# A change to a kernel

A Trainium2 kernel in Tile. Each change is traced through the code before it is run; then its result is given, and at the end why.

## The inputs

From the reference program:

~~~python
D_MODEL = 2048
BATCH = 1
SEQ = 256
DEPTH = 2
N_A_LAYERS = DEPTH // 2
N_B_LAYERS = DEPTH - N_A_LAYERS
EPS = 1e-6
SSM_EXPAND = 2
D_INNER = SSM_EXPAND * D_MODEL
SSM_HEAD_DIM = 64
SSM_HEADS = D_INNER // SSM_HEAD_DIM
SSM_GROUPS = 8
SSM_HEADS_PER_GROUP = SSM_HEADS // SSM_GROUPS
D_STATE = 128
CONV_WIDTH = 4
SSD_CHUNK = 128
D_BC = SSM_GROUPS * D_STATE
D_XBC = D_INNER + 2 * D_BC
D_IN_PROJ = D_INNER + D_XBC + SSM_HEADS
ATT_HEAD_DIM = 128
ATT_HEADS = D_MODEL // ATT_HEAD_DIM
D_ATT = ATT_HEADS * ATT_HEAD_DIM
Q_BLOCK = 128
FFN_MULT_OF = 256
D_FF = -(-8 * D_MODEL // (3 * FFN_MULT_OF)) * FFN_MULT_OF
kernel_name = 'yoco_mamba2_fox_hybrid'
_drawn_inputs = setup_inputs
def setup_inputs(seed: int = 0) -> dict:
    key = jax.random.key(seed)
    ks = jax.random.split(key, 24)
    f32 = jnp.float32
    def nrm(k, shape, scale):
        return jax.random.normal(k, shape, f32) * scale
    def gain(k, shape):
        return 1.0 + 0.02 * jax.random.normal(k, shape, f32)
    x = nrm(ks[0], (BATCH, SEQ, D_MODEL), 1.0)
    a_norm_w = gain(ks[1], (N_A_LAYERS, D_MODEL))
    a_in_proj = nrm(ks[2], (N_A_LAYERS, D_MODEL, D_IN_PROJ), D_MODEL ** -0.5)
    a_conv_w = nrm(ks[3], (N_A_LAYERS, CONV_WIDTH, D_XBC), CONV_WIDTH ** -0.5)
    a_conv_b = nrm(ks[4], (N_A_LAYERS, D_XBC), 0.02)
    dt0 = jnp.exp(jax.random.uniform(ks[5], (N_A_LAYERS, SSM_HEADS), f32, math.log(1e-3), math.log(1e-1)))
    a_dt_bias = dt0 + jnp.log(-jnp.expm1(-dt0))
    a_A_log = jnp.log(jax.random.uniform(ks[6], (N_A_LAYERS, SSM_HEADS), f32, 1.0, 16.0))
    a_D = 1.0 + 0.1 * jax.random.normal(ks[7], (N_A_LAYERS, SSM_HEADS), f32)
    a_gnorm_w = gain(ks[8], (N_A_LAYERS, D_INNER))
    a_out_proj = nrm(ks[9], (N_A_LAYERS, D_INNER, D_MODEL), D_INNER ** -0.5)
    kv_norm_w = gain(ks[10], (D_MODEL,))
    w_kvf = nrm(ks[11], (D_MODEL, 2 * D_ATT + ATT_HEADS), D_MODEL ** -0.5)
    b_f = jax.random.uniform(ks[12], (ATT_HEADS,), f32, 1.0, 4.0)
    k_norm_w = gain(ks[13], (ATT_HEAD_DIM,))
    b_norm_w = gain(ks[14], (N_B_LAYERS, D_MODEL))
    w_q = nrm(ks[15], (N_B_LAYERS, D_MODEL, D_ATT), D_MODEL ** -0.5)
    q_norm_w = gain(ks[16], (N_B_LAYERS, ATT_HEAD_DIM))
    w_o = nrm(ks[17], (N_B_LAYERS, D_ATT, D_MODEL), D_ATT ** -0.5)
    ffn_norm_w = gain(ks[18], (DEPTH, D_MODEL))
    w_gate_up = nrm(ks[19], (DEPTH, D_MODEL, 2 * D_FF), D_MODEL ** -0.5)
    w_down = nrm(ks[20], (DEPTH, D_FF, D_MODEL), D_FF ** -0.5)
    return {'x': x, 'a_norm_w': a_norm_w, 'a_in_proj': a_in_proj, 'a_conv_w': a_conv_w,
            'a_conv_b': a_conv_b, 'a_dt_bias': a_dt_bias, 'a_A_log': a_A_log, 'a_D': a_D,
            'a_gnorm_w': a_gnorm_w, 'a_out_proj': a_out_proj, 'kv_norm_w': kv_norm_w,
            'w_kvf': w_kvf, 'b_f': b_f, 'k_norm_w': k_norm_w, 'b_norm_w': b_norm_w,
            'w_q': w_q, 'q_norm_w': q_norm_w, 'w_o': w_o, 'ffn_norm_w': ffn_norm_w,
            'w_gate_up': w_gate_up, 'w_down': w_down}
def setup_inputs(seed=0):
    import zlib
    import numpy as np
    out = dict(_drawn_inputs(seed))
    spreads = {}
    factors = {'a_gnorm_w': 3.396,
     'kv_norm_w': 8.0,
     'k_norm_w': 8.0,
     'b_norm_w': 8.0,
     'q_norm_w': 8.0,
     'ffn_norm_w': 3.52}
    for name, (base, spread) in spreads.items():
        noise = np.random.default_rng([zlib.crc32(name.encode()), seed]).standard_normal(out[name].shape)
        drawn = base * np.exp(spread * noise) if base else spread * noise
        out[name] = jnp.asarray(drawn.astype(out[name].dtype))
    for name, factor in factors.items():
        out[name] = (out[name] * factor).astype(out[name].dtype)
    return out
~~~

## The kernel

This version passes the check below. Parts that the changes do not touch are left out, as marked.

~~~python
from collections import deque
from contextlib import ExitStack
import concourse.bass as bass
import concourse.tile as tile
from concourse import mybir
from concourse.masks import make_identity, make_upper_triangular
from concourse._compat import with_exitstack
F32 = mybir.dt.float32
F32R = mybir.dt.float32r
AF = mybir.ActivationFunctionType
ALU = mybir.AluOpType
AX = mybir.AxisListType
PSUM = bass.MemoryType.PSUM
DRAM = bass.MemoryType.DRAM
P = 128
T = 256
NT = T // P
DM = 2048
KD = DM // P
NB = 512
DI = 4096
G = 8
NH = 64
HPG = NH // G
HD = 64
DFF = 5632
NFB = DFF // NB
AH = 16
EPS = 1e-6
# ... lines 30 to 41 stand in the diff
C_CW = 114
# ... lines 43 to 92 stand in the diff
        while not (t.evac if evac else t.done):
# ... lines 94 to 100 stand in the diff
class Slot:
    def __init__(self):
        self.tile, self.task = None, None
class Unit:
    def __init__(self, blk, kg, src, width, pieces):
        self.blk, self.kg, self.src, self.width, self.pieces = blk, kg, src, width, pieces
        self.raw = None
class Block:
    def __init__(self, xs, done, fills=None, wcol=None):
        self.xs, self.done, self.fills, self.wcol = xs, done, fills, wcol
        self.units, self.ps, self.task = [], None, None
@with_exitstack
def kernel_body(ctx: ExitStack, tc: tile.TileContext, xT_d, x_d, cols_d, rows_d, wdt_d, win_d,
                     wout_d, gu0_d, dn0_d, wq_d, wk_d, wf_d, wv_d, wo_d, gu1_d, dn1_d, out_d):
    nc = tc.nc
    ctx.enter_context(tc.manual_schedule())
    const = ctx.enter_context(tc.tile_pool(name="const", bufs=1))
    slots = ctx.enter_context(tc.tile_pool(name="slots", bufs=15))
    wraw = ctx.enter_context(tc.tile_pool(name="wraw", bufs=RAW))
    wspl = ctx.enter_context(tc.tile_pool(name="wspl", bufs=SPL))
    work = ctx.enter_context(tc.tile_pool(name="work", bufs=4))
    phase = ctx.enter_context(tc.tile_pool(name="phase", bufs=1))
# ... lines 123 to 130 left out
    def slot(shape, dtype=F32, name="sl"):
        return slots.tile(shape, dtype, tag="slot", name=nm(name))
    def bank(shape):
        return mis.tile(shape, F32, tag="mis", name=nm("mis"))
    def tok(name):
        return work.tile([P, NB], F32, tag="tok", name=nm(name))
    def tiny(width, name):
        return small.tile([P, width], F32, tag=f"{name}{width}", name=nm(name))
    flow = Flow()
    spawn = flow.spawn
    def split_hi(hi, src, scal=None):
        if scal is None:
# ... lines 143 to 145 left out
    def split_lo(hi, lo, src, scal=None):
        if scal is None:
            nc.vector.tensor_tensor(out=lo, in0=src, in1=hi.bitcast(F32), op=ALU.subtract)
        else:
            nc.vector.scalar_tensor_tensor(out=lo, in0=src, scalar=scal, in1=hi.bitcast(F32),
                                           op0=ALU.mult, op1=ALU.subtract)
# ... lines 152 to 157 left out
    table = const.tile([P, 8], F32, name="table")
    nc.vector.memset(table, 0.0)
    nc.scalar.copy(out=table, in_=table)
# ... lines 161 to 172 left out
    h = const.tile([P, NT, DM], F32, name="h")
    def col(i):
        return cols[:, i:i + 1]
    blocks = []
    def wide(xs, src, done, fills=None, wcol=None):
        b = Block(xs, done, fills, wcol)
        for kg in range(len(xs)):
            b.units.append(Unit(b, kg, src[kg].rearrange("p (k n) -> p k n", n=NB), NB, [[0, 1], [2, 3]]))
        blocks.append(b)
    def narrow(xs, src, width, done, wcol=None):
        b = Block(xs, done, None, wcol)
        b.units.append(Unit(b, 0, src, width, [list(range(KT * len(xs)))]))
        blocks.append(b)
    def slot_of(s):
        flow.finish(s.task)
        return s.tile
    def load(u, apart=False, before=None):
        n = sum(len(p) for p in u.pieces)
        u.raw = wraw.tile([P, n, u.width], F32, tag="wraw", name=nm("wraw"))
        for ks in u.pieces if apart else [range(n)]:
            if before is not None:
                before(ks)
# ... lines 195 to 200 stand in the diff
        wcol = u.blk.wcol
        if wcol is None:
            split(hi, lo, raw)
        elif u.width == NB:
            for i, k in enumerate(ks):
                split(hi[:, i, :], lo[:, i, :], raw[:, i, :], col(wcol + u.kg * KT + k))
        else:
            nc.vector.tensor_tensor(out=raw, in0=raw, in1=cols[:, wcol:wcol + n].unsqueeze(2).to_broadcast([P, n, u.width]),
                                    op=ALU.mult)
            split(hi, lo, raw)
        return hi, lo
    def stream(pre_load, pre_split):
        pieces = [(u, ks) for b in blocks for u in b.units for ks in u.pieces]
        units = [u for b in blocks for u in b.units]
        parts = {}
        loaded = [0]
        def load_to(n):
            while loaded[0] < min(n, len(units)):
                i = loaded[0]
                if i in pre_load:
                    pre_load[i]()
                load(units[i], i < 2, load_x0 if i == 0 else None)
                loaded[0] += 1
        def split_to(n):
            for i in range(len(parts), min(n, len(pieces))):
                u, ks = pieces[i]
                if i in pre_split:
                    pre_split[i]()
                parts[i] = split_piece(u, ks)
                if ks is u.pieces[-1]:
                    load_to(units.index(u) + 1 + RAW)
        load_to(RAW)
        split_to(SPL - 1)
        held = deque()
        for i, (u, ks) in enumerate(pieces):
            b = u.blk
            nk = KT * len(b.xs)
            split_to(i + SPL)
            hi, lo = parts[i]
            if u.width < NB:
                psT = bank([u.width, T])
                for k in ks:
                    s = slot_of(b.xs[k // KT])
                    xh, xl = s[:, 0, k % KT, :], s[:, 1, k % KT, :]
# ... lines 245 to 250 stand in the diff
                held.append(b)
                if len(held) > 2:
                    flow.finish(held.popleft().task, evac=True)
                b.ps = [acc.tile([P, u.width], F32, tag="acc", name=nm("acc")) for _ in range(NT)]
            last = u is b.units[-1] and ks is u.pieces[-1]
            order = [(j, t) for j in range(len(ks)) for t in range(NT)]
            if last:
                order = [(j, t) for t in range(NT) for j in range(len(ks))]
            for n, (j, t) in enumerate(order):
                k = u.kg * KT + ks[j]
                s = slot_of(b.xs[k // KT])
                xh = s[:, 0, k % KT, t * P:(t + 1) * P]
                xl = s[:, 1, k % KT, t * P:(t + 1) * P]
                nc.tensor.matmul(b.ps[t], lhsT=xh, rhs=hi[:, j, :], start=k == 0, stop=False)
# ... lines 265 to 270 stand in the diff
                if b.fills is not None:
                    b.fills.task = b.task
        for q in (flow.urgent, flow.mid, flow.lazy):
            while q:
                flow.finish(q[-1])
                q.popleft()
    def rsqrt_of(ss, n, width):
        ms = tiny(width, "ms")
        nc.vector.tensor_scalar(out=ms, in0=ss, scalar1=1.0 / n, scalar2=EPS, op0=ALU.mult, op1=ALU.add)
        r = tiny(width, "rs")
        nc.gpsimd.tensor_tensor(out=r, in0=ms, in1=mhalf[:, :width], op=ALU.pow)
        return r
    def sumsq(src, out1):
        nc.scalar.activation(tok("junk"), src, AF.Square, accum_out=out1)
    def to_slot(dst, src, wcol):
        s = dst.tile = slot([P, 2, KT, T], F32R, "xT")
        for half in range(2):
            ps = bank([P, 2, T])
# ... lines 289 to 298 stand in the diff
                    split_hi(s[:, 0, k, :], ps[:, f, :], col(wcol + k))
# ... lines 300 to 306 stand in the diff
    def softplus(v, n):
        tmp = tok("sp")
# ... lines 309 to 331 stand in the diff
        r = [None]
        def done(j):
            def run(ps):
# ... lines 335 to 347 stand in the diff
                    r[0] = rsqrt_of(tot, DM, NT)
            return run
        for j in range(4):
            wide(xs, w_d[j], done(j), nxt[j])
        return nxt, r
    def ffn_up(xs, r, gu_d):
        acts = [Slot() for _ in range(NFB)]
        sg = {}
        def gate(nb):
            def run(ps):
                sg[nb] = []
                for t in range(NT):
# ... lines 360 to 366 stand in the diff
                s = sg[nb]
# ... lines 368 to 376 stand in the diff
            wide(xs, gu_d[2 * nb], gate(nb))
            wide(xs, gu_d[2 * nb + 1], up(nb), acts[nb])
        return acts
    ssm = phase.tile([P, 8, NH], F32, tag="c2", name="ssm")
    dt, a_t, acum = ssm[:, 0:2, :], ssm[:, 2:4, :], ssm[:, 4:6, :]
    aneg, ea = ssm[:, 6, :], ssm[:, 7, :]
    acT_d = dram.tile([NH, T], F32, name="acT_d")
    rstd = const.tile([P, NT], F32, name="rstd")
    xs1 = [Slot() for _ in range(4)]
    xraw = [None] * 4
    def load_x(kg):
        if kg % 2 == 0:
            xraw[kg] = slot([P, 2, KT, T], F32, "xraw")
            xraw[kg + 1] = xraw[kg]
        if kg > 0:
            nc.sync.dma_start(out=xraw[kg][:, kg % 2], in_=xT_d[:, kg * KT:(kg + 1) * KT, :])
    def load_x0(ks):
        nc.sync.dma_start(out=xraw[0][:, 0, ks[0]:ks[-1] + 1], in_=xT_d[:, ks[0]:ks[-1] + 1, :])
    def split_x(kg):
        def run():
# ... lines 397 to 415 stand in the diff
                nc.tensor.matmul(ps[:, t, :], lhsT=red[:, a, t * P:(t + 1) * P], rhs=ones[:, 0:2],
                                 start=a == 0, stop=a == 1)
# ... lines 418 to 424 stand in the diff
    def dt_done(psT):
        ps = yield from turn(psT, NH)
        for t in range(NT):
# ... lines 428 to 473 stand in the diff
            for f in range(2):
# ... lines 475 to 497 stand in the diff
        def run(ps):
# ... lines 499 to 516 stand in the diff
    ssd_task = [None] * G
    def x_done(g):
        def run(ps):
            if g % 2 == 0:
                xs_pair[g // 2] = slot([P, 2, NT, NB], F32, "xs")
            xf = slot([P, 4, T], F32, "xf")
            yield from conv_block(ps, 4 * g, xf)
            spawn(x_back(g, xf), flow.mid)
# ... lines 525 to 538 stand in the diff
    def per_head(ap):
        return ap.unsqueeze(2).to_broadcast([P, HPG, HD])
    def ssd(g):
        hs = slice(g * HPG, (g + 1) * HPG)
        bt, ct = bc[0][:, g], bc[1][:, g]
# ... lines 544 to 604 stand in the diff
            zs = []
            for t in range(NT):
# ... lines 607 to 613 stand in the diff
        yield ssd_task[g]
        xg = xs_of(g)
# ... lines 616 to 631 stand in the diff
            nc.sync.dma_start(out=h[:, t], in_=x_v[:, t])
    for i in range(2):
        wide(xs1, win_d[i], bc_done(i))
    narrow(xs1, wdt_d, NH, dt_done)
    for i in range(2, 4):
        wide(xs1, win_d[i], bc_done(i))
    for g in range(G):
        wide(xs1, win_d[4 + g], x_done(g))
    for g in range(G):
        wide(xs1, win_d[12 + g], z_done(g))
    xs2, r2 = out_stage(ys, wout_d, C_F0)
    act0 = ffn_up(xs2, r2, gu0_d)
    xsq, r3 = out_stage(act0, dn0_d, None)
    qT, kT, cub, oT = [None] * 2, [None] * 2, [None] * 2, [Slot() for _ in range(4)]
    at = {}
    def qk_done(j, wc, dst):
        def run(ps):
            if dst is qT and j == 0:
                r3sq = at["r3sq"] = phase.tile([P, NT], F32, tag="r3sq", name="r3sq")
                nc.vector.tensor_tensor(out=r3sq, in0=r3[0], in1=r3[0], op=ALU.mult)
                at["r3"] = phase.tile([P, NT], F32, tag="r3", name="r3")
                nc.vector.tensor_copy(out=at["r3"], in_=r3[0])
            if j % 2 == 0:
                dst[j // 2] = slot([P, 8, T], F32, "qkT")
            rr, r3sq = at["r3"], at["r3sq"]
            sqs = []
            for t in range(NT):
# ... lines 659 to 691 stand in the diff
        return run
    def f_done(psT):
        ps = yield from turn(psT, AH)
        lf = phase.tile([P, NT, AH], F32, tag="lf", name="lf")
        cum = at["cum"] = phase.tile([P, NT, AH], F32, tag="cum", name="cum")
        for t in range(NT):
# ... lines 698 to 710 stand in the diff
        nc.tensor.matmul(pcu[:, 1, :], lhsT=triu, rhs=lf[:, 1, :], start=False, stop=True)
        pcT = bank([P, T])
# ... lines 713 to 719 stand in the diff
        cuT_d = dram.tile([AH, T], F32, name="cuT_d")
        nc.gpsimd.dma_start(out=cuT_d, in_=cuT[:AH, :T])
# ... lines 722 to 732 stand in the diff
        heads = (h0, h0 + 1)
        cm = {hh: at["cm"][:, hh % 2] for hh in heads}
        pl, mx, sm = {}, {}, {}
        for hh in heads:
            q, k, cb = qT[hh // 8][:, hh % 8], kT[hh // 8][:, hh % 8], cub[hh // 8][:, hh % 8]
            nc.vector.scalar_tensor_tensor(out=cm[hh][:, 0:P], in0=cb[:, 0:P], scalar=cum[:, 0, hh:hh + 1],
                                           in1=amask[:, 1, :], op0=ALU.subtract, op1=ALU.subtract)
            nc.vector.scalar_tensor_tensor(out=cm[hh][:, P:3 * P], in0=cb, scalar=cum[:, 1, hh:hh + 1],
                                           in1=amask.rearrange("p a s -> p (a s)"), op0=ALU.subtract, op1=ALU.subtract)
# ... lines 742 to 791 stand in the diff
            nc.tensor.matmul(po[:, 0:P], lhsT=vs[0], rhs=pT[:, 0, :], start=True, stop=True)
            nc.tensor.matmul(po[:, P:T], lhsT=vs[0], rhs=pT[:, 1, :], start=True, stop=False)
# ... lines 794 to 802 stand in the diff
        wide(xsq, wq_d[j], qk_done(j, C_QW, qT), wcol=C_BN)
    narrow(xsq, wf_d, AH, f_done, C_KV)
    for kind, j in ("k0", "v0", "k1", "v1", "k2", "k3", "v2", "v3"):
        j = int(j)
        if kind == "k":
            wide(xsq, wk_d[j], qk_done(j, C_KW, kT), wcol=C_KV)
        else:
            wide(xsq, wv_d[j], v_done(j), wcol=C_KV)
    xs4, r4 = out_stage(oT, wo_d, C_F1)
    act1 = ffn_up(xs4, r4, gu1_d)
    out_v = out_d.rearrange("(t p) d -> p t d", p=P)
    def final(j):
        def run(ps):
            cs = slice(j * NB, (j + 1) * NB)
# ... lines 817 to 823 stand in the diff
    pre_load = {i: (lambda i=i: load_x(i)) for i in range(4)}
    pre_load[5] = late_loads
    pre_load[12] = load_h
    pre_split = {0: lambda: flow.advance(split_x(0)), 1: lambda: flow.advance(xs1[0].task),
# ... lines 828 to 834 stand in the diff
        nc.tensor.matmul(warm, lhsT=ident, rhs=ident, start=True, stop=True)
    stream(pre_load, pre_split)
def _blocks(w):
    import numpy as np
    k, n = w.shape
    w = w.reshape(k // 512, KT, P, n // NB, NB)
    return np.ascontiguousarray(w.transpose(3, 0, 2, 1, 4)).reshape(n // NB, k // 512, P, KT * NB)
def _narrow(w):
    import numpy as np
    k, n = w.shape
    return np.ascontiguousarray(w.reshape(k // P, P, n).transpose(1, 0, 2))
def _cols(v):
    return v.reshape(-1, P).T
def _layout(i):
    import numpy as np
    i = {k: np.asarray(v) for k, v in i.items()}
    x = i["x"][0]
    w_in = i["a_in_proj"][0]
    z, xx, b, c, dtw = np.split(w_in, [DI, 2 * DI, 2 * DI + 1024, 2 * DI + 2048], axis=1)
    cw = np.concatenate([i["a_conv_w"][0], i["a_conv_b"]], axis=0)
    cw = cw.reshape(5, 48, P).transpose(2, 1, 0).reshape(P, 240)
    cols = np.concatenate([_cols(i["a_norm_w"][0]), _cols(i["ffn_norm_w"][0]), _cols(i["kv_norm_w"]),
# ... lines 857 to 881 left out
def kernel(**inputs):
# ... lines 883 to 885 left out
    from concourse import mybir as _mybir
    from concourse.bass_utils import run_bass_kernel_spmd as _run
    nc = _bacc.Bacc("TRN2", target_bir_lowering=False, num_devices=1, dynamic_dma_scratch_size=4096)
    arrays, args = {}, []
    for name, a in _layout(inputs).items():
        a = _np.ascontiguousarray(a)
        arrays[f"in_{name}_dram"] = a
        args.append(nc.dram_tensor(f"in_{name}_dram", a.shape, _mybir.dt.from_np(a.dtype), kind="ExternalInput").ap())
    args.append(nc.dram_tensor("out_0_dram", (T, DM), _mybir.dt.float32, kind="ExternalOutput").ap())
# ... lines 895 to 898 left out
~~~

## The check

Each version is built for the chip and then run in the instruction-level simulator with its race detector on. The run must end, and the outputs must be finite and agree with the reference within bounds. A version can fail by a data race, a semaphore race, a deadlock, NaN or inf, wrong values, a read of memory that it has not written, or a refusal by the build. The simulator fills memory that was never written with NaN and refuses most reads of bytes that still belong to an earlier tile. Tile gives a tile its slot at its first write; tiles of one tag take their slots in the order in which the code first writes them, while other ready work may be reordered; a deadlock over slots is found when the kernel is built.

## Change 1, to the kernel above

~~~diff
--- before.py
+++ after.py
@@ -30,12 +30,12 @@
 SCALE = 128.0 ** -0.5
 BIG = 1e30
 KT = 4
-WARM = 11
+WARM = 9
 RAW = 3
 SPL = 4
-RATE_V = 0.72
-RATE_A = 0.85
-SAVED = 4
+LAT = 0.3
+STEP = 1.3
+AHEAD = (3.0, 2.5, 2.0)
 C_AN, C_F0, C_KV, C_BN, C_F1 = 0, 16, 32, 48, 64
 C_GN = 80
 C_QW, C_KW = 112, 113
@@ -43,50 +43,73 @@
 NCOLS = C_CW + 48 * 5
 R_DTB, R_AL, R_D, R_BF = 0, 64, 128, 192
 NROWS = 208
-class Lag(int):
-    pass
-class Work(tuple):
-    pass
+class Do(tuple):
+    def __add__(self, other):
+        return Do(tuple(self) + tuple(other))
+def E(us):
+    return Do((("E", us, None),))
+def V(us):
+    return Do((("V", us, None),))
+def A(us, table=None):
+    return Do((("A", us, table),))
+def Q(us):
+    return Do((("Q", us, None),))
+EXP, SILU = "exp", "silu"
+SYNC = object()
 EVAC = object()
 class Task:
-    def __init__(self, gen, queue):
-        self.gen, self.queue = gen, queue
-        self.done, self.evac, self.wake, self.on = False, False, 0, None
+    def __init__(self, gen, queue, ready=0.0):
+        self.gen, self.queue, self.ready = gen, queue, ready
+        self.done, self.evac, self.sync, self.on = False, False, False, None
 class Flow:
     def __init__(self):
         self.urgent, self.mid, self.lazy = deque(), deque(), deque()
-        self.now, self.vector, self.scalar = 0, 0.0, 0.0
+        self.at = {"E": 0.0, "A": 0.0, "V": 0.0, "Q": 0.0}
+        self.table, self.current = None, None
     def spawn(self, gen, queue=None):
         q = self.urgent if queue is None else queue
-        t = Task(gen, q)
+        t = Task(gen, q, max(self.at["E"], self.current.ready if self.current else 0.0) + LAT)
         q.append(t)
         return t
+    def work(self, eng, us, ready=0.0, table=None):
+        if table is not None and table != self.table:
+            self.table = table
+            us += 1.3
+        self.at[eng] = max(self.at[eng], ready) + us
+        return self.at[eng]
     def advance(self, t):
+        outer, self.current = self.current, t
+        t.sync = False
         try:
             v = next(t.gen)
+            if isinstance(v, Task):
+                t.on = v
+            elif v is SYNC:
+                t.sync = True
+            elif v is EVAC:
+                t.evac = True
+            else:
+                for eng, us, table in v:
+                    t.ready = self.work(eng, us, t.ready, table) + LAT
         except StopIteration:
             t.done = t.evac = True
-            return
-        if isinstance(v, Task):
-            t.on = v
-        elif isinstance(v, Lag):
-            t.wake = self.now + v
-        elif v is EVAC:
-            t.evac = True
-        else:
-            self.vector -= v[0]
-            self.scalar -= v[1]
+        self.current = outer
+    def waits(self, t):
+        if t.on is not None and t.on.done:
+            t.ready = max(t.ready, t.on.ready)
+            t.on = None
+        return t.on is not None
     def pump(self):
-        self.now += 1
-        self.vector = min(self.vector + RATE_V, SAVED * RATE_V)
-        self.scalar = min(self.scalar + RATE_A, SAVED * RATE_A)
-        for q in (self.urgent, self.mid, self.lazy):
-            while q and self.vector > 0 and self.scalar > 0:
+        for q, ahead in ((self.urgent, AHEAD[0]), (self.mid, AHEAD[1]), (self.lazy, AHEAD[2])):
+            while q:
                 t = q[0]
+                now = self.at["E"]
                 if t.done:
                     q.popleft()
-                elif t.wake > self.now or (t.on is not None and not t.on.done):
+                elif self.waits(t) or t.ready > now + (0.0 if t.sync else ahead):
                     break
+                elif max(self.at["A"], self.at["V"]) > now + ahead:
+                    return
                 else:
                     self.advance(t)
     def finish(self, t, evac=False):
@@ -94,7 +117,7 @@
             first = t.queue[0]
             if first.done:
                 t.queue.popleft()
-            elif first.on is not None and not first.on.done:
+            elif self.waits(first):
                 self.finish(first.on)
             else:
                 self.advance(first)
@@ -195,6 +218,8 @@
             nc.sync.dma_start(out=u.raw[:, ks[0]:ks[-1] + 1, :], in_=u.src[:, ks[0]:ks[-1] + 1, :])
     def split_piece(u, ks):
         n = len(ks)
+        us = n * u.width / 1024
+        flow.work("V", 1.14 * us, flow.work("A", 0.95 * us, flow.at["E"]) + LAT)
         hi = wspl.tile([P, n, u.width], F32R, tag="whi", name=nm("whi"))
         lo = wspl.tile([P, n, u.width], F32R, tag="wlo", name=nm("wlo"))
         raw = u.raw[:, ks[0]:ks[0] + n, :]
@@ -245,6 +270,7 @@
                     nc.tensor.matmul(psT, lhsT=hi[:, k, :], rhs=xh, start=k == 0, stop=False)
                     nc.tensor.matmul(psT, lhsT=lo[:, k, :], rhs=xh, start=False, stop=False)
                     nc.tensor.matmul(psT, lhsT=hi[:, k, :], rhs=xl, start=False, stop=k == nk - 1)
+                flow.work("E", 0.33 * len(ks))
                 b.task = spawn(b.done(psT))
                 continue
             if b.ps is None:
@@ -265,6 +291,7 @@
                 nc.tensor.matmul(b.ps[t], lhsT=xh, rhs=lo[:, j, :], start=False, stop=False)
                 nc.tensor.matmul(b.ps[t], lhsT=xl, rhs=hi[:, j, :], start=False, stop=k == nk - 1)
                 if n % 2 == 1:
+                    flow.work("E", STEP)
                     flow.pump()
             if last:
                 b.task = spawn(b.done(b.ps))
@@ -289,10 +316,10 @@
             for f in range(2):
                 for t in range(NT):
                     nc.tensor.transpose(ps[:, f, t * P:(t + 1) * P], src(t, 2 * half + f), ident)
-            yield Work((0.1, 0.1))
+            yield E(0.43)
             if wcol is None:
                 split(s[:, 0, 2 * half:2 * half + 2, :], s[:, 1, 2 * half:2 * half + 2, :], ps)
-                yield Work((0.6, 0.5))
+                yield A(0.48) + V(0.6)
             else:
                 for f in range(2):
                     k = 2 * half + f
@@ -300,7 +327,7 @@
                 for f in range(2):
                     k = 2 * half + f
                     split_lo(s[:, 0, k, :], s[:, 1, k, :], ps[:, f, :], col(wcol + k))
-                yield Work((0.75, 0.8))
+                yield A(0.72) + V(0.8)
     def h_slot(dst, j, wcol):
         yield from to_slot(dst, lambda t, f: h[:, t, (4 * j + f) * P:(4 * j + f + 1) * P],
                            None if wcol is None else wcol + 4 * j)
@@ -309,23 +336,23 @@
         av, u, z, z2 = (tmp[:, i * P:i * P + n] for i in range(4))
         nc.vector.scalar_tensor_tensor(out=av, in0=v, scalar=-1.0, in1=v, op0=ALU.mult, op1=ALU.max)
         nc.scalar.activation(u, av, AF.Exp, scale=-1.0)
-        yield Lag(1)
+        yield V(0.15) + A(0.15, EXP)
         nc.vector.tensor_scalar(out=av, in0=u, scalar1=2.0, scalar2=None, op0=ALU.add)
         nc.vector.reciprocal(out=av, in_=av)
         nc.vector.tensor_tensor(out=z, in0=u, in1=av, op=ALU.mult)
         nc.vector.tensor_tensor(out=z2, in0=z, in1=z, op=ALU.mult)
-        yield Work((1.0, 0))
+        yield V(1.0)
         q = av
         m = 8
         nc.vector.tensor_scalar(out=q, in0=z2, scalar1=1.0 / (2 * m + 1), scalar2=None, op0=ALU.mult)
         for k in range(m - 1, 0, -1):
             nc.vector.scalar_tensor_tensor(out=q, in0=q, scalar=1.0 / (2 * k + 1), in1=z2, op0=ALU.add, op1=ALU.mult)
             if k % 3 == 0:
-                yield Work((0.6, 0))
+                yield V(0.6)
         nc.vector.scalar_tensor_tensor(out=q, in0=q, scalar=1.0, in1=z, op0=ALU.add, op1=ALU.mult)
         nc.vector.tensor_scalar(out=v, in0=v, scalar1=0.0, scalar2=None, op0=ALU.max)
         nc.vector.scalar_tensor_tensor(out=v, in0=q, scalar=2.0, in1=v, op0=ALU.mult, op1=ALU.add)
-        yield Work((0.6, 0))
+        yield V(0.6)
     def out_stage(xs, w_d, wcol):
         ss = const.tile([P, NT, 4], F32, name=nm("ss"))
         nxt = [Slot() for _ in range(4)]
@@ -335,13 +362,13 @@
                 for t in range(NT):
                     hb = h[:, t, j * NB:(j + 1) * NB]
                     nc.vector.tensor_tensor(out=hb, in0=hb, in1=ps[t], op=ALU.add)
-                    yield Work((0.6, 0))
+                    yield V(0.6)
                 yield EVAC
+                yield SYNC
+                yield from h_slot(nxt[j], j, wcol)
                 for t in range(NT):
                     sumsq(h[:, t, j * NB:(j + 1) * NB], ss[:, t, j:j + 1])
-                    yield Work((0, 0.6))
-                yield Lag(2)
-                yield from h_slot(nxt[j], j, wcol)
+                    yield A(0.6)
                 if j == 3:
                     tot = tiny(NT, "tot")
                     nc.vector.tensor_reduce(out=tot, in_=ss, axis=AX.X, op=ALU.add)
@@ -360,7 +387,7 @@
                     s = tok("sg")
                     nc.scalar.activation(s, ps[t], AF.Silu, scale=r[0][:, t:t + 1])
                     sg[nb].append(s)
-                    yield Work((0, 0.6))
+                    yield A(0.6, SILU)
             return run
         def up(nb):
             def run(ps):
@@ -368,9 +395,9 @@
                 for t in range(NT):
                     nc.vector.scalar_tensor_tensor(out=s[t], in0=ps[t], scalar=r[0][:, t:t + 1], in1=s[t],
                                                    op0=ALU.mult, op1=ALU.mult)
-                    yield Work((0.66, 0))
+                    yield V(0.66)
                 yield EVAC
-                yield Lag(2)
+                yield SYNC
                 yield from to_slot(acts[nb], lambda t, f: s[t][:, f * P:(f + 1) * P], None)
             return run
         for nb in range(NFB):
@@ -397,19 +424,19 @@
             s = xs1[kg].tile = slot([P, 2, KT, T], F32R, "xT")
             for k in range(KT):
                 split(s[:, 0, k, :], s[:, 1, k, :], xraw[kg][:, kg % 2, k, :], col(C_AN + kg * KT + k))
-                yield Work((0.33, 0.4))
+                yield A(0.4) + V(0.4)
         xs1[kg].task = spawn(run())
         return xs1[kg].task
     def stats():
         sq = [slot([P, 2, KT, T], F32, "sq") for _ in range(2)]
         for kg in range(4):
             nc.scalar.activation(sq[kg // 2][:, kg % 2], xraw[kg][:, kg % 2], AF.Square)
-            yield Work((0, 0.9))
+            yield A(0.95)
         red = tok("red").rearrange("p (a t) -> p a t", t=T)
         for a in range(2):
             nc.vector.tensor_reduce(out=red[:, a], in_=sq[a].rearrange("p g k t -> p t (g k)"), axis=AX.X, op=ALU.add)
-            yield Work((2.2, 0))
-        yield Lag(2)
+            yield V(2.2)
+        yield SYNC
         ps = bank([P, NT, 2])
         for t in range(NT):
             for a in range(2):
@@ -418,7 +445,7 @@
         ms = tiny(NT, "ms")
         nc.vector.tensor_scalar(out=ms, in0=ps[:, :, 0], scalar1=1.0 / DM, scalar2=EPS, op0=ALU.mult, op1=ALU.add)
         nc.gpsimd.tensor_tensor(out=rstd, in0=ms, in1=mhalf[:, :NT], op=ALU.pow)
-        yield Lag(2)
+        yield E(0.5) + V(0.1) + Q(0.96)
     def late_loads():
         nc.sync.dma_start(out=rows, in_=rows_d.partition_broadcast(P))
     x_v = x_d.rearrange("(t p) d -> p t d", p=P)
@@ -428,46 +455,47 @@
             nc.vector.scalar_tensor_tensor(out=dt[:, t], in0=ps[:, t], scalar=rstd[:, t:t + 1],
                                            in1=rows[:, R_DTB:R_DTB + NH], op0=ALU.mult, op1=ALU.add)
         spawn(decay(), flow.mid)
-        yield Work((0.3, 0))
+        yield V(0.3)
     def turn(psT, n):
         raw = tok("nar")
         nc.scalar.copy(out=raw[:n, :T], in_=psT)
+        yield A(0.3)
         yield EVAC
-        yield Lag(2)
+        yield SYNC
         ps = bank([P, NT, n])
         for t in range(NT):
             nc.tensor.transpose(ps[:, t, :], raw[:n, t * P:(t + 1) * P], ident[:n, :n])
-        yield Work((0.1, 0.1))
+        yield E(0.2)
         return ps
     def decay():
         yield from softplus(dt.rearrange("p t h -> p (t h)"), NT * NH)
         nc.scalar.activation(aneg, rows[:, R_AL:R_AL + NH], AF.Exp)
         for t in range(NT):
             nc.vector.scalar_tensor_tensor(out=a_t[:, t], in0=dt[:, t], scalar=-1.0, in1=aneg, op0=ALU.mult, op1=ALU.mult)
-        yield Work((0.3, 0.2))
-        yield Lag(4)
+        yield A(0.15, EXP) + V(0.3)
+        yield SYNC
         psa = bank([P, NT, NH])
         for t in range(NT):
             nc.tensor.matmul(psa[:, t, :], lhsT=triu, rhs=a_t[:, t, :], start=True, stop=True)
         psT = bank([P, T])
         for t in range(NT):
             nc.tensor.matmul(psT[:NH, t * P:(t + 1) * P], lhsT=a_t[:, t, :], rhs=triu, start=True, stop=True)
-        yield Work((0.1, 0.1))
+        yield E(0.6)
         nc.scalar.copy(out=acum, in_=psa)
         nc.scalar.activation(ea, acum[:, 1, :], AF.Exp)
         acT = tok("acT")
         nc.scalar.copy(out=acT[:NH, :T], in_=psT[:NH, :])
         nc.gpsimd.dma_start(out=acT_d, in_=acT[:NH, :T])
-        yield Work((0, 0.9))
+        yield A(0.9, EXP)
     def conv_block(ps, blk0, dst):
         u = []
         for t in range(NT):
             ut = tok("u")
             nc.scalar.activation(ut, ps[t], AF.Copy, scale=rstd[:, t:t + 1])
             u.append(ut)
-            yield Work((0, 0.6))
+            yield A(0.57)
         yield EVAC
-        yield Lag(2)
+        yield SYNC
         pt = [None, None]
         for half in range(2):
             pt[half] = bank([P, 2, T])
@@ -475,23 +503,23 @@
                 for t in range(NT):
                     nc.tensor.transpose(pt[half][:, f, t * P:(t + 1) * P],
                                         u[t][:, (2 * half + f) * P:(2 * half + f + 1) * P], ident)
-            yield Work((0.1, 0.1))
+            yield E(0.43)
         for f in range(2):
             for half in range(2):
                 i = 2 * half + f
                 w = C_CW + 5 * (blk0 + i)
                 nc.scalar.activation(dst[:, i, :], pt[half][:, f, :], AF.Identity, scale=col(w + 3), bias=col(w + 4))
-            yield Work((0, 0.9))
+            yield A(0.9)
             for s in (1, 2, 3):
                 for half in range(2):
                     i = 2 * half + f
                     w = C_CW + 5 * (blk0 + i)
                     nc.vector.scalar_tensor_tensor(out=dst[:, i, s:], in0=pt[half][:, f, :T - s], scalar=col(w + 3 - s),
                                                    in1=dst[:, i, s:], op0=ALU.mult, op1=ALU.add)
-                yield Work((0.7, 0))
-            yield Lag(1)
+                yield V(0.7)
         nc.scalar.activation(dst, dst, AF.Silu)
-        yield Work((0, 1.6))
+        yield A(0.95, SILU)
+    stat = []
     bc = [None] * 2
     btok = phase.tile([P, G, P], F32, tag="c4", name="btok")
     def bc_done(i):
@@ -499,18 +527,19 @@
             if i % 2 == 0:
                 bc[i // 2] = slot([P, G, T], F32, "bc")
             dst = bc[i // 2][:, 4 * (i % 2):4 * (i % 2) + 4, :]
+            yield stat[0]
             yield from conv_block(ps, 32 + 4 * i, dst)
             if i < 2:
                 spawn(to_btok(i, dst), flow.mid)
         return run
     def to_btok(i, dst):
-        yield Lag(5)
+        yield SYNC
         pb = bank([P, 4, P])
         for f in range(4):
             nc.tensor.transpose(pb[:, f, :], dst[:, f, 0:P], ident)
-        yield Work((0.1, 0.1))
+        yield E(0.43)
         nc.scalar.copy(out=btok[:, 4 * i:4 * i + 4, :], in_=pb)
-        yield Work((0, 0.5))
+        yield A(0.5)
     xs_pair = [None] * 4
     def xs_of(g):
         return xs_pair[g // 2][:, g % 2]
@@ -525,14 +554,14 @@
         return run
     def x_back(g, xf):
         xg = xs_of(g)
-        yield Lag(5)
+        yield SYNC
         for t in range(NT):
             pt = bank([P, 4, P])
             for f in range(4):
                 nc.tensor.transpose(pt[:, f, :], xf[:, f, t * P:(t + 1) * P], ident)
-            yield Work((0.1, 0.1))
+            yield E(0.43)
             nc.scalar.copy(out=xg[:, t], in_=pt.rearrange("p f q -> p (f q)"))
-            yield Work((0, 0.5))
+            yield A(0.5)
         ssd_task[g] = spawn(ssd(g), flow.lazy)
     def by_head(ap):
         return ap.rearrange("p (h d) -> p h d", d=HD)
@@ -544,61 +573,63 @@
         xg = xs_of(g)
         e = slot([P, HPG, T], F32, "e")
         nc.gpsimd.dma_start(out=e, in_=acT_d[hs, :].partition_broadcast(P))
+        loaded = flow.at["E"] + 7.0
         x2 = slot([P, 3, NB], F32, "x2")
-        for c in range(NT):
-            nc.vector.tensor_tensor(out=by_head(x2[:, c]), in0=by_head(xg[:, c]), in1=per_head(dt[:, c, hs]), op=ALU.mult)
-            yield Work((0.6, 0))
         pc = bank([P, NT, P])
         for c in range(NT):
             nc.tensor.matmul(pc[:, c, :], lhsT=bt[:, c * P:(c + 1) * P], rhs=ct[:, c * P:(c + 1) * P],
                              start=True, stop=True)
+        yield E(0.43)
+        for c in range(NT):
+            nc.vector.tensor_tensor(out=by_head(x2[:, c]), in0=by_head(xg[:, c]), in1=per_head(dt[:, c, hs]), op=ALU.mult)
+            yield V(0.6)
         for c in range(NT):
             nc.vector.tensor_tensor(out=by_head(xg[:, c]), in0=by_head(xg[:, c]),
                                     in1=per_head(rows[:, R_D + g * HPG:R_D + (g + 1) * HPG]), op=ALU.mult)
-            yield Work((0.6, 0))
+            yield V(0.6)
         cbm = phase.tile([P, NT, P], F32, tag="c15", name=nm("cbm"), bufs=4)
         nc.vector.tensor_tensor(out=cbm, in0=pc, in1=triu.unsqueeze(1).to_broadcast([P, NT, P]), op=ALU.mult)
-        yield Work((0.4, 0))
+        yield V(0.33)
+        flow.current.ready = max(flow.current.ready, loaded)
+        yield SYNC
         for k in range(0, HPG, 2):
             for i in (k, k + 1):
                 for c in range(NT):
                     ec = e[:, i, c * P:(c + 1) * P]
                     nc.vector.tensor_scalar(out=ec, in0=ec, scalar1=acum[:, c, g * HPG + i:g * HPG + i + 1], scalar2=0.0,
                                             op0=ALU.subtract, op1=ALU.min)
-            yield Work((0.6, 0))
+            yield V(0.8)
         nc.scalar.activation(e, e, AF.Exp)
-        yield Work((0, 3.1))
-        yield Lag(2)
+        yield A(1.8, EXP)
         nc.vector.tensor_tensor(out=by_head(x2[:, 2]), in0=by_head(x2[:, 0]), in1=per_head(e[:, :, P - 1]), op=ALU.mult)
-        yield Work((0.6, 0))
+        yield V(0.6)
         for c in range(NT):
             for k in range(0, HPG, 4):
                 ec = e[:, k:k + 4, c * P:(c + 1) * P]
                 nc.vector.tensor_tensor(out=ec, in0=ec, in1=cbm[:, c, :].unsqueeze(1).to_broadcast([P, 4, P]), op=ALU.mult)
-                yield Work((0.6, 0))
-        yield Lag(2)
+                yield V(0.6)
+        yield SYNC
         pst = bank([P, NB])
         nc.tensor.matmul(pst, lhsT=btok[:, g, :], rhs=x2[:, 2], start=True, stop=True)
-        yield Work((0.1, 0.1))
+        yield E(0.85)
         nc.scalar.copy(out=x2[:, 2], in_=pst)
-        yield Work((0, 0.5))
-        yield Lag(2)
+        yield A(0.48)
         for c in range(NT):
             py = bank([P, NB])
             for k in range(HPG):
                 nc.tensor.matmul(py[:, k * HD:(k + 1) * HD], lhsT=e[:, k, c * P:(c + 1) * P], rhs=x2[:, c, k * HD:(k + 1) * HD],
                                  start=True, stop=True)
-            yield Work((0.1, 0.1))
+            yield E(1.7)
             nc.vector.tensor_tensor(out=xg[:, c], in0=xg[:, c], in1=py, op=ALU.add)
-            yield Work((0.6, 0))
+            yield V(0.6)
         po = bank([P, NB])
         nc.tensor.matmul(po, lhsT=ct[:, P:T], rhs=x2[:, 2], start=True, stop=True)
-        yield Work((0.1, 0.1))
+        yield E(0.85)
         yo = tok("yo")
         nc.vector.tensor_tensor(out=by_head(yo), in0=by_head(po), in1=per_head(ea[:, hs]), op=ALU.mult)
-        yield Work((0.6, 0))
+        yield V(0.6)
         nc.vector.tensor_tensor(out=xg[:, 1], in0=xg[:, 1], in1=yo, op=ALU.add)
-        yield Work((0.6, 0))
+        yield V(0.6)
     ys = [Slot() for _ in range(G)]
     def z_done(g):
         def run(ps):
@@ -607,7 +638,7 @@
                 z = tok("zs")
                 nc.scalar.activation(z, ps[t], AF.Silu, scale=rstd[:, t:t + 1])
                 zs.append(z)
-                yield Work((0, 0.6))
+                yield A(0.57, SILU)
             ys[g].task = spawn(gate_y(g, zs), flow.mid)
         return run
     def gate_y(g, zs):
@@ -616,16 +647,16 @@
         ssg = tiny(NT, "ssg")
         for t in range(NT):
             nc.vector.tensor_tensor(out=xg[:, t], in0=xg[:, t], in1=zs[t], op=ALU.mult)
-            yield Work((0.6, 0))
+            yield V(0.6)
         for t in range(NT):
             nc.scalar.activation(zs[t], xg[:, t], AF.Square, accum_out=ssg[:, t:t + 1])
-            yield Work((0, 0.6))
+            yield A(0.6)
         rg = rsqrt_of(ssg, NB, NT)
-        yield Lag(1)
+        yield V(0.08) + Q(0.96)
         for t in range(NT):
             nc.scalar.activation(xg[:, t], xg[:, t], AF.Copy, scale=rg[:, t:t + 1])
-            yield Work((0, 0.6))
-        yield Lag(4)
+            yield A(0.6)
+        yield SYNC
         yield from to_slot(ys[g], lambda t, f: xg[:, t, f * P:(f + 1) * P], C_GN + 4 * g)
     def load_h():
         for t in range(NT):
@@ -659,33 +690,32 @@
                 sq = tok("sq")
                 nc.scalar.activation(sq, ps[t], AF.Square)
                 sqs.append(sq)
-                yield Work((0, 0.5))
+                yield A(0.48)
             rs = []
             for t in range(NT):
                 s4 = tiny(4, "s")
                 nc.vector.tensor_reduce(out=s4, in_=sqs[t].rearrange("p (h d) -> p h d", d=P), axis=AX.X, op=ALU.add)
                 nc.vector.tensor_scalar(out=s4, in0=s4, scalar1=r3sq[:, t:t + 1], scalar2=None, op0=ALU.mult)
                 rs.append(rsqrt_of(s4, P, 4))
-                yield Work((0.75, 0))
-            yield Lag(1)
+                yield V(0.85) + Q(0.96)
             for t in range(NT):
                 nc.vector.tensor_scalar(out=rs[t], in0=rs[t], scalar1=rr[:, t:t + 1], scalar2=None, op0=ALU.mult)
                 nc.vector.tensor_tensor(out=sqs[t].rearrange("p (h d) -> p h d", d=P),
                                         in0=ps[t].rearrange("p (h d) -> p h d", d=P),
                                         in1=rs[t].unsqueeze(2).to_broadcast([P, 4, P]), op=ALU.mult)
-                yield Work((0.7, 0))
+                yield V(0.75)
             yield EVAC
-            yield Lag(2)
+            yield SYNC
             for t in range(NT):
                 pt = bank([P, 4, P])
                 for f in range(4):
                     nc.tensor.transpose(pt[:, f, :], sqs[t][:, f * P:(f + 1) * P], ident)
-                yield Work((0.1, 0.1))
+                yield E(0.43)
                 nc.scalar.activation(dst[j // 2][:, 4 * (j % 2):4 * (j % 2) + 4, t * P:(t + 1) * P], pt, AF.Copy,
                                      scale=col(wc))
-                yield Work((0, 0.6))
+                yield A(0.57)
             if dst is kT:
-                at["k", j].done = True
+                at["k", j].done, at["k", j].ready = True, flow.current.ready
             if dst is kT and j == 0:
                 for i in (0, 2):
                     at["sm", i] = spawn(softmax(i), flow.lazy)
@@ -698,13 +728,13 @@
             nc.vector.scalar_tensor_tensor(out=lf[:, t], in0=ps[:, t], scalar=at["r3"][:, t:t + 1], in1=rows[:, R_BF:R_BF + AH],
                                            op0=ALU.mult, op1=ALU.add)
         spawn(gates(lf, cum), flow.mid)
-        yield Work((0.2, 0))
+        yield V(0.2)
     def gates(lf, cum):
         nlf = lf.rearrange("p t h -> p (t h)")
         nc.vector.tensor_scalar(out=nlf, in0=nlf, scalar1=-1.0, scalar2=None, op0=ALU.mult)
         yield from softplus(nlf, NT * AH)
         nc.vector.tensor_scalar(out=nlf, in0=nlf, scalar1=-1.0, scalar2=None, op0=ALU.mult)
-        yield Lag(4)
+        yield SYNC
         pcu = bank([P, NT, AH])
         nc.tensor.matmul(pcu[:, 0, :], lhsT=triu, rhs=lf[:, 0, :], start=True, stop=True)
         nc.tensor.matmul(pcu[:, 1, :], lhsT=ones, rhs=lf[:, 0, :], start=True, stop=False)
@@ -713,7 +743,7 @@
         nc.tensor.matmul(pcT[:AH, 0:P], lhsT=lf[:, 0, :], rhs=triu, start=True, stop=True)
         nc.tensor.matmul(pcT[:AH, P:T], lhsT=lf[:, 0, :], rhs=ones, start=True, stop=False)
         nc.tensor.matmul(pcT[:AH, P:T], lhsT=lf[:, 1, :], rhs=triu, start=False, stop=True)
-        yield Work((0.1, 0.1))
+        yield E(0.5)
         nc.scalar.copy(out=cum, in_=pcu)
         cuT = tok("cuT")
         nc.scalar.copy(out=cuT[:AH, :T], in_=pcT[:AH, :])
@@ -722,11 +752,11 @@
         for i in range(2):
             cub[i] = slot([P, 8, T], F32, "cub")
             nc.gpsimd.dma_start(out=cub[i], in_=cuT_d[8 * i:8 * i + 8, :].partition_broadcast(P))
-        yield Work((0, 0.5))
+        yield A(0.5)
     PARTS = ((0, slice(0, P)), (1, slice(P, 3 * P)))
     def softmax(h0):
         yield at["k", h0 // 4]
-        yield Lag(2)
+        yield SYNC
         cum = at["cum"]
         if h0 == 0:
             at["cm"] = phase.tile([P, 2, 3 * P], F32, tag="c4", name="cm")
@@ -742,50 +772,48 @@
             pl[hh] = bank([P, 3 * P])
             nc.tensor.matmul(pl[hh][:, 0:P], lhsT=q[:, 0:P], rhs=k[:, 0:P], start=True, stop=True)
             nc.tensor.matmul(pl[hh][:, P:3 * P], lhsT=q[:, P:T], rhs=k, start=True, stop=True)
-            yield Work((0.6, 0))
+            yield V(0.6) + E(0.65)
         for hh in heads:
             nc.vector.scalar_tensor_tensor(out=cm[hh], in0=pl[hh], scalar=SCALE, in1=cm[hh], op0=ALU.mult, op1=ALU.subtract)
             mx[hh], sm[hh] = tiny(2, "mx"), tiny(2, "sm")
             for b, sl in PARTS:
                 nc.vector.tensor_reduce(out=mx[hh][:, b:b + 1], in_=cm[hh][:, sl], axis=AX.X, op=ALU.max, negate=True)
-            yield Work((1.0, 0))
+            yield V(1.0)
             for b, sl in PARTS:
                 nc.scalar.activation(cm[hh][:, sl], cm[hh][:, sl], AF.Exp, bias=mx[hh][:, b:b + 1],
                                      accum_out=sm[hh][:, b:b + 1])
-            yield Work((0, 0.65))
-        yield Lag(1)
+            yield A(0.65, EXP)
         for hh in heads:
             nc.vector.reciprocal(out=sm[hh], in_=sm[hh])
             for b, sl in PARTS:
                 nc.vector.tensor_scalar(out=cm[hh][:, sl], in0=cm[hh][:, sl], scalar1=sm[hh][:, b:b + 1], scalar2=None,
                                         op0=ALU.mult)
-            yield Work((0.55, 0))
-        yield Lag(3)
+            yield V(0.55)
+        yield SYNC
         pp = {}
         for hh in heads:
             pp[hh] = bank([P, 3, P])
             for i in range(3):
                 nc.tensor.transpose(pp[hh][:, i, :], cm[hh][:, i * P:(i + 1) * P], ident)
-            yield Work((0.1, 0.1))
+            yield E(0.32)
             at["pT", hh] = phase.tile([P, 3, P], F32, tag="c15", name=nm("pT"), bufs=4)
             nc.scalar.copy(out=at["pT", hh], in_=pp[hh])
-            yield Work((0, 0.4))
+            yield A(0.37)
     def v_done(j):
         def run(ps):
             v = slot([P, NT, NB], F32, "v")
             for t in range(NT):
                 nc.scalar.activation(v[:, t], ps[t], AF.Copy, scale=at["r3"][:, t:t + 1])
-                yield Work((0, 0.6))
+                yield A(0.57)
             oT[j].task = spawn(values(j, v), flow.mid)
         return run
     def values(j, v):
         s = oT[j].tile = slot([P, 2, KT, T], F32R, "oT")
-        yield Lag(3)
+        yield SYNC
         for i in range(4):
             hh = 4 * j + i
-            if not at["sm", hh - hh % 2].done:
-                yield at["sm", hh - hh % 2]
-                yield Lag(3)
+            yield at["sm", hh - hh % 2]
+            yield SYNC
             pT = at["pT", hh]
             po = bank([P, T])
             vs = [v[:, t, i * P:(i + 1) * P] for t in range(NT)]
@@ -794,9 +822,9 @@
             nc.tensor.matmul(po[:, P:T], lhsT=vs[1], rhs=pT[:, 2, :], start=False, stop=True)
             if hh % 2 == 1 and hh + 3 < AH:
                 at["sm", hh + 3] = spawn(softmax(hh + 3), flow.lazy)
-            yield Work((0.1, 0.1))
+            yield E(0.64)
             split(s[:, 0, i, :], s[:, 1, i, :], po)
-            yield Work((0.33, 0.4))
+            yield A(0.4) + V(0.4)
     for j in range(4):
         at["k", j] = Task(None, None)
     for j in range(4):
@@ -817,7 +845,7 @@
             for t in range(NT):
                 nc.vector.tensor_tensor(out=h[:, t, cs], in0=h[:, t, cs], in1=ps[t], op=ALU.add)
                 nc.sync.dma_start(out=out_v[:, t, cs], in_=h[:, t, cs])
-                yield Work((0.6, 0))
+                yield V(0.6)
         return run
     for j in range(4):
         wide(act1, dn1_d[j], final(j))
@@ -828,7 +856,7 @@
                  2: lambda: flow.finish(xs1[0].task)}
     for i in range(1, 4):
         pre_split[2 * i + 1] = lambda i=i: flow.finish(split_x(i))
-    pre_split[8] = lambda: spawn(stats())
+    pre_split[8] = lambda: stat.append(spawn(stats()))
     blocks[0].units[0].pieces = [[0], [1], [2, 3]]
     warm = bank([P, P])
     for _ in range(WARM):
~~~

### Trace

1. Hunks in order.
- Constants: `WARM` 11 to 9; the rate constants become `LAT`, `STEP`, `AHEAD`.
- `Lag`/`Work` become `Do` with `E`, `V`, `A`, `Q`, and `SYNC`. `Task` and `Flow` become a clock model of four engines.
- `finish` uses `waits`. `split_piece` and `stream` add `flow.work` bookkeeping.
- `to_slot`, `softplus`, `turn`, `decay`, `conv_block`, `to_btok`, `x_back`, `z_done`, `gate_y`, `qk_done`, `gates`, `v_done` and `final` change only their yields, except that `qk_done` also sets `at["k", j].ready`.
- `out_stage`: `h_slot` now precedes `sumsq` (tags tok, mis, slot).
- `bc_done` gains `yield stat[0]`; `pre_split[8]` fills `stat`.
- `ssd`: the `pc` bank and its matmuls move ahead of the `x2` multiplies; `loaded` raises `ready`.
- `values`: the `done` guard becomes an unconditional yield.

2. Is the new Python sound? `E(us)` returns `Do((("E", us, None),))`, so the loop `for eng, us, table in v` unpacks triples. `A(0.48) + V(0.6)` goes through `__add__` and stays a `Do`. All four keys exist in `self.at`. Every printed use of `Lag`, `Work`, `wake` and `now` as a field is replaced. `flow.current.ready` in `ssd` is read only inside `next(t.gen)`, where `advance` has set `self.current = t`; the outer value is restored even after `StopIteration`.

3. Can the pump or finish loop for ever? Each pass of the inner loop pops, breaks, returns or advances. A task held by `SYNC` is not held by `finish`, which calls `advance` whatever `ready` is. So the model changes only the order in which instructions are emitted; Tile still derives the semaphores from accesses. The remaining danger is a changed order that reads a tile before its write, or wants a slot too early.

4. `stat[0]`: is it filled in time? Block 0 has pieces [0],[1],[2,3] plus 3 units of 2, so 9 pieces, 0 to 8. `split_to(i + SPL)` at i=5 covers piece 8 and calls `pre_split[8]`, before block 0 ends at piece 8. The stats task enters `urgent` ahead of `bc_done(0)`, so FIFO order has `rstd` written before `conv_block` reads it. When stats is done, `waits` clears `on`.

5. `out_stage` reorder. `h_slot` reads `h` after both `tensor_tensor` adds; `sumsq` also reads `h` and writes only `tok("junk")` and `ss`. For j=3 all four `ss` columns were written by earlier urgent tasks, then `tot` and `r[0]` follow. `gate(0)` reads `r[0]` from a later urgent task, so it is set. The first qk task likewise follows `r3`. Moving the sums costs only time.

6. `ssd` reorder. `x2[:, c]` is still computed from `xg` before `xg` is scaled by D. `pc` needs `bt`, `ct`, both finished in urgent before `x_done(0)`; `acT_d` comes from `decay`, earlier in mid than `x_back(0)`, which spawns `ssd(0)`. `pc` is now held over four vector yields rather than two.

7. Does that longer hold exhaust the mis banks? The bank count is in left-out lines. Accumulators: `if len(held) > 2` leaves one unfinished predecessor and the new block, 2 × 2 = 4 of the 8 banks the Trainium skill gives per partition in its PSUM page. Simultaneous mis tiles: urgent conv holds `pt[0]`, `pt[1]`; mid `x_back` holds 1; lazy `ssd` holds 1: 4 in all. Before the change the same maximum was reachable, since `pc` was already held across two yields. In attention: qk 1, `values` 1, `pl` 2, again 4. The demand does not rise; the pool's size is not printed.

8. Tag tok, 4 slots. Conv holds 2 `u`, mid `sp` 1, lazy `yo` 1. Gate/up holds 2 `sg`, and the next gate comes after `up` in FIFO. The z stage is sharper: `gate_y(g)` holds 2 `zs`, `z_done(g+1)` takes 2, and a late `yo` would be a fifth. Could `yo` of `ssd(g)` wait on `zs(g)`, whose release waits on `ssd(g)`? It needs `ssd` to fall about eight blocks behind. A block gives 16 pumps × 1.3 = 20.8 µs plus about 7 µs of other E work. Its V load with `ssd` is about 9.1 (splits) + 4.2 + 11 = 24.3, below 28. Even at 1.5 blocks per `ssd`, `ssd(g)` ends near block 1.5(g+1), before z block 8+g. The multiplies and squares of `gate_y(g)` come early in a task of roughly 13 µs, shorter than a block, so `zs(g)` is free before the third pair. Pacing, not a hard guard, closes this.

9. Slots, 15 of them. X stage: xs1 4, bc 2, pairs 4, xf up to 2, e and x2 2: 14. Z stage at g=3: 4 + 4 ys + 3 pairs + bc 2 + e, x2 = 15. At g=5 with `ssd(7)` still live it would be 16, but step 8 has that task finished. Ffn: xs2 4 + acts 11 = 15. Attention: xsq 4, q/k/cub 6, v up to 4, oT 1: 15, and each finished `values` returns a v.

10. `values` and `softmax`. `yield at["sm", ...]` on a finished task sets `on`, and `waits` clears it. `sm(hh+3)` is spawned after the matmuls of odd `hh` are issued, so at most four `pT` are outstanding, matching `bufs=4`. Could `finish` reach `Task(None, None)`? Before `slot_of(oT[0])` at the first wo block, `held` pops v2 and drains urgent past k3, so every `at["k", j]` is done.

11. Could `softmax(0)` read `cub[0]` while it is `None`? It waits for k0's whole task; `gates` is spawned by `f_done` near the start of block k0. q3's tail is about 9 µs, `turn` 2, `gates` about 8: near 20 µs, against a block of over 21 plus k0's own 9 µs. `mid` is also served ahead of `lazy`. The margin is moderate but positive.

12. Other matters. `WARM` 9 only drops two throwaway matmuls. Operands, shapes, start/stop flags and tile sizes are unchanged, so legality and space are as before.

13. Weighing. No printed line makes a fault certain. The riskiest new placement is the longer-held `pc` together with the tok demand of the z stage; the unchanged peak of four banks, and the early release in `gate_y` set by the priority of mid over lazy, close them. A slot deadlock from altered pacing is the residual risk. The forecast is a pass.

Verdict before the run: it passes the check (chance of passing: 80 in 100).

### Result

The version deadlocked.

~~~text
DeadlockException: Deadlock detected!
Tile wraw_565_3552 (needed by I-3553, InstDMACopy from kernel.py::218) is waiting for a slot of tag 'wraw' of pool 'wraw' (bufs=3); all of that tag's slots are held by wraw_541_3411, wraw_546_3445, wraw_551_3482.
Tile yo_562_3545 (needed by I-3546, InstTensorTensor from kernel.py::629) is waiting for a slot of tag 'tok' of pool 'work' (bufs=4); all of that tag's slots are held by zs_529_3328, zs_530_3330, zs_554_3492, zs_555_3494.
If the tiles on a line above must be live at the same time, raise bufs= for their tag or give some of them another tag.
  line 923, in kernel: with _tile.TileContext(nc) as tc:
~~~

## Trying a fix

Step 8 names this cycle but dismisses it. In the message, `yo_562`, first written by the `tensor_tensor` at line 629, wants a fifth `tok` slot; `zs_529`, `zs_530`, `zs_554` and `zs_555` hold four. `z_done` fills each pair, but `gate_y` reads it only after `yield ssd_task[g]`. The new `ready > now + ahead` pacing lets lazy `ssd` fall behind, so a second pair precedes `yo`, and the pairs' reads come later in engine order. `wraw_565_3552` waits behind the stalled stream. A repair must limit the outstanding `zs` pairs to one, whatever the pace. The same lag reaches tag `slot`: at `ys[5]`, xs1 4, bc 2, pairs 2, ys 6 and live `e`, `x2` make 16 of 15, so `ssd(7)` must finish first. Dependencies supply both and leave the clock model alone.

~~~diff
--- before.py
+++ after.py
@@ -634,4 +634,6 @@
     def z_done(g):
         def run(ps):
+            if g > 0:
+                yield ys[g - 1].task
             zs = []
             for t in range(NT):
@@ -643,5 +645,5 @@
         return run
     def gate_y(g, zs):
-        yield ssd_task[g]
+        yield ssd_task[min(g + 2, G - 1)]
         xg = xs_of(g)
         ssg = tiny(NT, "ssg")
~~~

Each `zs` pair is now taken after the previous `gate_y` ends, so two `zs` plus `yo` need three of four `tok` slots. `ys[5]` comes after `ssd(7)`, leaving 12 slots; `ys[3]` and `ys[4]` reach exactly 15. Mid order puts every `x_back` before `gate_y`, so the awaited task exists, and `finish` follows the chain urgent, mid, lazy without a cycle. Later pacing shifts, and attention may hide another fault, but its counted peaks fit. A pass is likelier than not. Chance of passing: 77 in 100.

The patched version passed the check.

The run confirms that the two waits together pass the check; it tested neither alone and was not run on a chip. The patch cures the circular wait but orders more than needed: below g=5, waiting for `ssd(g + 2)` is not required, and `z_done` waits for all of `gate_y`, giving up overlap between groups. "A repair must limit the outstanding `zs` pairs to one" is too strong: two pairs fit four slots where `yo` takes none.

## Why change 1 failed

The rule comes from Tile's slot handling: a tile's first write waits until the last use of an earlier tile in its slot, so that use must not stand behind the write in engine order. Before the change the same `yo` request stood there, and no wait bounded it; only the old pacing (`Lag`, `RATE_V`, `RATE_A`) kept the order benign.

On a chip. The build stops while the instructions are being ordered, so no program exists and nothing reaches a chip.

The trace in hindsight. Step 8 failed. It asked the right question, "a late `yo` would be a fifth", then closed it with "Pacing, not a hard guard, closes this". It compared only Vector throughput (24.3 against 28 µs) and assumed 1.5 blocks per `ssd`. Its closing bound, `zs(g)` free "before the third pair", is too weak as well: two pairs already fill the four slots, so while the second pair is live the first must be released before `yo` is written.

For `ssd` it omitted latency: every modelled yield adds `LAT`, `SYNC` holds a task until its `ready`, and lazy tasks run one after another. The wait for `loaded` is 7.0. The chain to the end of `e` adds 8.0 of work and 10 × 0.3, and the rest 7.98 and 9 × 0.3: about 28.7 µs, before table switches, queueing, or lost pumps at `max(self.at["A"], self.at["V"]) > now + ahead`. That is already about a block's length. It does not by itself prove the needed lag, but it removes the claimed margin.

Step 9's dismissal of sixteen slots at g=5 leaned on step 8 and falls with it; the patched version orders `ssd(7)` first, so no run shows whether that fault would occur. Step 13's "early release in `gate_y`" overlooked that the release follows `yield ssd_task[g]`. Step 5 also slipped, without effect: column 3 of `ss` is written by the j=3 task itself, just before `tot`, not by an earlier task.

To carry over. When a change replaces the pacing of interleaved tasks, list for each shared tag which tiles can be live while their releasing task waits on another task that still needs that tag. Require slots enough for all of them, or a wait in the code that bounds them, since a throughput estimate without latencies and queue order does not.
